# A change to a kernel

A Trainium2 kernel in raw Bass. Each change is traced through the code before it is run; then its result is given, and at the end why.

## The inputs

From the reference program:

~~~python
D_MODEL = 1024
BATCH = 1
SEQ = 1024
DEPTH = 1
CHUNK = 64
N_MEM = 256
EPS = 1e-6
GDN_HEADS = 4
GDN_DK = 128
GDN_DV = 128
CONV_K = 4
DSA_HEADS = 8
DSA_HD = 64
IDX_HEADS = 16
IDX_HD = 64
TOPK_MAX = 256
XA_HEADS = 4
XA_HD = 128
D_FF = ((8 * D_MODEL + 3 * 256 - 1) // (3 * 256)) * 256
GDN_KEY_DIM = GDN_HEADS * GDN_DK
GDN_VAL_DIM = GDN_HEADS * GDN_DV
GDN_CONV_CH = 2 * GDN_KEY_DIM + GDN_VAL_DIM
DSA_DIM = DSA_HEADS * DSA_HD
IDX_Q_DIM = IDX_HEADS * IDX_HD
IN_SPLITS = (GDN_CONV_CH, GDN_VAL_DIM, GDN_HEADS, GDN_HEADS,
             DSA_DIM, DSA_DIM, DSA_DIM, IDX_Q_DIM, IDX_HD, IDX_HEADS)
D_IN = GDN_CONV_CH + GDN_VAL_DIM + 2 * GDN_HEADS + 3 * DSA_DIM + IDX_Q_DIM + IDX_HD + IDX_HEADS
D_MIX = GDN_VAL_DIM + DSA_DIM
XA_DIM = XA_HEADS * XA_HD
kernel_name = "hybrid_gdn_dsa_memxattn_block"
_drawn_inputs = setup_inputs
def setup_inputs(seed: int = 0) -> dict:
    key = jax.random.key(seed)
    ks = jax.random.split(key, 24)
    f32 = jnp.float32
    def dense(k, fan_in, fan_out):
        return jax.random.normal(k, (DEPTH, fan_in, fan_out), f32) * fan_in ** -0.5
    def gain(k, n):
        return 1.0 + 0.02 * jax.random.normal(k, (DEPTH, n), f32)
    x = jax.random.normal(ks[0], (BATCH, SEQ, D_MODEL), f32)
    mem = jax.random.normal(ks[1], (BATCH, N_MEM, D_MODEL), f32)
    dt = jnp.exp(jax.random.uniform(ks[6], (DEPTH, GDN_HEADS), f32, np.log(1e-3), np.log(1e-1)))
    return {
        "x": x,
        "mem": mem,
        "g_mix": gain(ks[2], D_MODEL),
        "w_in": dense(ks[3], D_MODEL, D_IN),
        "conv_w": jax.random.normal(ks[4], (DEPTH, CONV_K, GDN_CONV_CH), f32) * CONV_K ** -0.5,
        "a_log": jnp.log(jax.random.uniform(ks[5], (DEPTH, GDN_HEADS), f32, 1.0, 16.0)),
        "dt_bias": dt + jnp.log(-jnp.expm1(-dt)),
        "g_gdn_out": gain(ks[7], GDN_DV),
        "g_q_dsa": gain(ks[8], DSA_HD),
        "g_k_dsa": gain(ks[9], DSA_HD),
        "w_out": dense(ks[10], D_MIX, D_MODEL),
        "g_xattn": gain(ks[11], D_MODEL),
        "g_mem": gain(ks[12], D_MODEL),
        "w_xq": dense(ks[13], D_MODEL, XA_DIM),
        "w_xkv": dense(ks[14], D_MODEL, 2 * XA_DIM),
        "g_xq": gain(ks[15], XA_HD),
        "g_xk": gain(ks[16], XA_HD),
        "w_xo": dense(ks[17], XA_DIM, D_MODEL),
        "g_ffn": gain(ks[18], D_MODEL),
        "w_gu": dense(ks[19], D_MODEL, 2 * D_FF),
        "w_down": dense(ks[20], D_FF, D_MODEL),
    }
def setup_inputs(seed=0):
    import zlib
    import numpy as np
    out = dict(_drawn_inputs(seed))
    spreads = {}
    factors = {'g_gdn_out': 6.555,
     'g_q_dsa': 8.0,
     'g_k_dsa': 8.0,
     'g_xattn': 8.0,
     'g_mem': 8.0,
     'g_xq': 8.0,
     'g_xk': 8.0,
     'g_ffn': 4.264}
    for name, (base, spread) in spreads.items():
        noise = np.random.default_rng([zlib.crc32(name.encode()), seed]).standard_normal(out[name].shape)
        drawn = base * np.exp(spread * noise) if base else spread * noise
        out[name] = __import__('jax').numpy.asarray(drawn.astype(out[name].dtype))
    for name, factor in factors.items():
        out[name] = (out[name] * factor).astype(out[name].dtype)
    return out
~~~

## The kernel

This version passes the check below. Parts that the changes do not touch are left out, as marked.

~~~python
from contextlib import ExitStack
import concourse.bass as bass
from concourse import mybir
F32 = mybir.dt.float32
F32R = mybir.dt.float32r
ALU = mybir.AluOpType
ACT = mybir.ActivationFunctionType
AX = mybir.AxisListType.X
P = 128
SEQ, D, N_MEM = 1024, 1024, 256
CHUNK = 64
KT = D // P
TT = SEQ // P
# ... lines 14 to 17 left out
SH, SD = 8, 64
# ... lines 19 to 31 left out
RING = 3
class Steps:
    def __init__(self, sem, names):
        self.sem, self.names, self.n = sem, list(names), 0
        self.at = {x: i + 1 for i, x in enumerate(self.names)}
# ... lines 37 to 43 left out
    def wait(self, eng, name, rnd=0):
# ... lines 45 to 47 left out
def build_layer(nc, x, mem, g_mix, w_in, conv_w, a_log, dt_bias, g_gdn_out, g_q_dsa, g_k_dsa, w_out,
                g_xattn, g_mem, w_xq, w_xkv, g_xq, g_xk, w_xo, g_ffn, w_gu, w_down, out):
    ctx = ExitStack()
    with ctx:
        base = (nc.sbuf_base + 63) // 64 * 64
        def at(name, shape, kb, dt=F32):
            return nc.alloc_sbuf_tensor_at(name, shape, dt, offset=base + int(kb * KB))
        def sem(name):
            return ctx.enter_context(nc.semaphore(name))
# ... lines 57 to 59 left out
        z_dram = nc.dram_tensor("z_spill", (GH, P, SEQ), F32, kind="Internal").ap()
        kv_dram = nc.dram_tensor("kv_spill", (P, 2 * 4 * N_MEM), F32, kind="Internal").ap()
        d_dram = nc.dram_tensor("dsa_spill", (12, P, SEQ), F32, kind="Internal").ap()
# ... lines 63 to 101 left out
        WR = at("WR", [P, RING, 1024], 20)
        WS = at("WS", [P, RING, 2, 1024], 32, F32R)
        HS = at("HS", [P, 2, KT, SEQ], 56, F32R)
        X = at("X", [P, TT, D], 120)
# ... lines 106 to 131 left out
        S = at("S", [P, 2, BANK], 116)
        yA = at("yA", [P, 4, SEQ], 186)
        Sl = at("Sl", [P, BANK], 202)
        vn = at("vn", [P, BANK], 204)
        zS = at("zS", [P, 4, SEQ], 152)
        qD = at("qD", [P, 4, SEQ], 100)
        kD = at("kD", [P, 4, SEQ], 136)
        sqh = at("sqh", [P, 2, BANK], 96)
        sdH = at("sdH", [P, BANK], 56)
        rsH = at("rsH", [P, BANK], 58)
        vraw = at("vraw", [P, 4, SEQ], 186)
        yB = at("yB", [P, 4, SEQ], 152)
# ... lines 144 to 149 stand in the diff
        kr = at("kr", [P, 4, N_MEM], 194)
        vr = at("vr", [P, 4, N_MEM], 198)
        gM = at("gM", [P, D], 202)
        sqk = at("sqk", [P, 4, N_MEM], 176)
        kv0 = at("kv0", [P, 2, 4 * N_MEM], 140)
        kvX = at("kvX", [P, 2, 4 * N_MEM], 192)
        qX = at("qX", [P, 4, SEQ], 168)
        sqx = at("sqx", [P, 4, SEQ], 152)
        Pb = at("Pb", [P, 2, 4 * N_MEM], 72)
        PTx = at("PTx", [P, 4, 2, BANK], 104)
# ... lines 160 to 174 left out
        N_OUT = len(units)
        units += [w_out0[k * P:(k + 1) * P, :] for k in range(8)]
        N_KV = len(units)
        units += [cols_of(w_xq0, a * P) for a in range(4)]
        N_XO = len(units)
        units += [w_xo0[k * P:(k + 1) * P, :] for k in range(4)]
        N_FF = len(units)
        PER = 6
        assert PER % RING == 0
        ups, pairs, freed = {}, {}, []
# ... lines 185 to 191 stand in the diff
        UPS_FF, PAIRS_FF = len(ups), len(pairs)
        landed = [sem(f"w_landed{i}") for i in range(RING)]
        landed_at, have = [], [0] * RING
        for n in range(N_FF):
            have[n % RING] += 32 if n == 0 else 16
            landed_at.append(have[n % RING])
        w_hi = sem("w_hi")
# ... lines 199 to 204 stand in the diff
        x_in = [sem(f"x_in{i}") for i in range(4)]
        row_in = sem("row_in")
        gB_in = sem("gB_in")
        met = sem("met")
        meetings = [0, 0, 0]
        def meet(i, eng):
            meetings[i] += 1
            eng.drain().then_inc(met, 1)
            eng.wait_ge(met, 3 * meetings[i])
        a_chain, d_chain, p_chain = sem("act_chain"), sem("dve_chain"), sem("pool_chain")
# ... lines 215 to 219 left out
        class Norm:
            def __init__(self, tag, X, n, dst, ready, nb=4):
                self.X, self.n, self.dst, self.ready, self.nb = X, n, dst, ready, nb
# ... lines 223 to 230 left out
        def norm_act(act, m, after=None):
            def evac(t):
                for j in range(2):
                    act.wait_ge(m.tr, 2 * t + j + 1)
                    act.activation(dst_of(m, 0, t, j), blocks(m.bank(t, j)), ACT.Copy).then_inc(m.hi, 1)
            for t in range(m.n):
# ... lines 237 to 239 left out
                act.activation(junk[:, t % 2, :], m.X[:, t, :], ACT.Square,
# ... lines 241 to 246 left out
                if after:
                    after(t)
            evac(m.n - 1)
        def norm_dve_lo(dve, m, t):
            for j in range(2):
                dve.wait_ge(m.hi, 2 * t + j + 1)
                dve.tensor_tensor(dst_of(m, 1, t, j), blocks(m.bank(t, j)),
                                  dst_of(m, 0, t, j).bitcast(F32), ALU.subtract).then_inc(m.lo, 1)
        def norm_dve_tile(dve, m, t, g_count):
# ... lines 256 to 262 left out
            dve.scalar_tensor_tensor(xn[:, t % 2, :], m.X[:, t, :], rs[:, t:t + 1], gB[:, :],
# ... lines 264 to 282 left out
        def up_pe(pe, n, src, width, ncol=P, between=None):
# ... lines 284 to 287 left out
            for half, (c, w) in enumerate(chunks(width)):
                acc = ps[0:ncol, 2 * (m % 2) + half, 0:w]
                for k in range(KT):
                    hi, lo = (WS[:, n % RING, s, k * ncol:(k + 1) * ncol] for s in (0, 1))
                    pe.matmul(acc, lo, src[:, 0, k, c:c + w], start=(k == 0), stop=False)
                    pe.matmul(acc, hi, src[:, 1, k, c:c + w], start=False, stop=False)
                    mm = pe.matmul(acc, hi, src[:, 0, k, c:c + w], start=False, stop=(k == KT - 1))
                    if between and half * KT + k + 1 < HALVES * KT:
                        between(half * KT + k)
            mm.then_inc(unit_done, 1)
        def up_bank(n, half):
            return ps[:, 2 * (ups[n] % 2) + half, :]
        def down_pe(pe, slots, split, blk, lhs, ready, after=None):
            for r in range(4):
                for s in range(2):
                    if r == 0:
                        pe.wait_ge(w_split, split - 1 + s)
                    if r % 2 == 0:
# ... lines 306 to 311 stand in the diff
                        xhi, xlo = lhs(s, t)
                        acc = ps[:, 4 + q, :]
                        pe.matmul(acc, xlo, whi, start=(s == 0), stop=False)
                        pe.matmul(acc, xhi, wlo, start=False, stop=False)
# ... lines 316 to 328 stand in the diff
                if after and h:
                    after(t)
        small_ev = sem("small_evac")
        wba_tr, wba_ev = sem("wba_tr"), sem("wba_ev")
        qi_hi = sem("qi_hi")
        qi_lo = sem("qi_lo")
        dots_out, relu_out, acc_out = sem("dots_out"), sem("relu_out"), sem("score_acc")
        entries = [(a, j, t, c, w) for a in range(8) for j in range(2) for t in range(TT) if (t + 1) * P > TOPK
                   for c, w in chunks((t + 1) * P)]
        PER_A = len(entries) // 8
# ... lines 339 to 344 left out
        norm1 = Norm("n1", X, TT, HS, lambda e, t: e.wait_ge(x_in[t // 2], 16), 2)
# ... lines 346 to 350 left out
        norm2 = Norm("n2", X, TT, HS, lambda e, t: e.wait_ge(down_add, 16 * 3 + 2 * t + 2), 2)
        norm3 = Norm("n3", X, TT, HS, lambda e, t: e.wait_ge(down_add, 16 * 5 + 2 * t + 2), 2)
# ... lines 353 to 362 left out
        gl = steps("gdn_pool", ["gM", "gU", "bM", "A", "Q", "X0", "T0"] + [f"X{s}" for s in LV])
# ... lines 364 to 376 left out
        lg, Lw, ex, rcp, nrm = (sem("dsa_" + x) for x in ("lg", "L", "exp", "r", "norm"))
        ptr, pta, ptd, pvd, dyb = (sem("dsa_" + x) for x in ("ptr", "pt_act", "pt_dve", "pv", "y"))
        duos = [(t, a) for q in range(TT // 2) for a in range(SH // 2) for t in (q, TT - 1 - q)]
        pt0 = [0]
        for t, a in duos:
            pt0.append(pt0[-1] + 2 * len(chunks((t + 1) * P)))
        def pt_banks(i):
            t = duos[i][0]
            per = chunks((t + 1) * P)
            return [(pt0[i] + hp * len(per) + k, hp, c, w) for hp in range(2) for k, (c, w) in enumerate(per)]
        def pt_bank(m):
            return (4, 5, 7)[m % 3]
        def pt_free(eng, m):
            if m % 2 == 0:
                eng.wait_ge(pta, m // 2 + 1)
# ... lines 392 to 398 stand in the diff
        x0p = steps("xq_pe", [f"st{u}" for u in range(4)])
        x0a = steps("xq_act", [f"sq{u}" for u in range(4)] + ["sd"])
        x0d = steps("xq_dve", ["rs"])
        x_max = sem("xa_rawmax")
        xlg, xmx, xex, xr, xpn, xptr, xpte = (sem("xa_" + x) for x in ("lg", "max", "exp", "r", "pn", "ptr", "pt"))
        xo_, xohi, xolo = sem("xa_o"), sem("xa_ohi"), sem("xa_olo")
        f_sil, f_prod, f_hi, f_lo = sem("ff_silu"), sem("ff_prod"), sem("ff_hi"), sem("ff_lo")
        f_half = sem("ff_half")
        out_sem = sem("out_stored")
        def bc(ap, shape):
# ... lines 409 to 415 left out
        def gdn_order(prep, scan_v, scan_s, dsa):
            for part in PREP:
                prep(0, part)
            for c in range(SEQ // CHUNK):
                parts = PREP[4 * (c % 4):4 * (c % 4) + 4] if c // 4 < 3 else []
                scan_v(c)
                for part in parts[:2]:
                    prep(c // 4 + 1, part)
                if 2 * (c - 12) in DSA_PARTS:
                    dsa(*DSA_PARTS[2 * (c - 12)])
                scan_s(c)
                for part in parts[2:]:
# ... lines 428 to 434 stand in the diff
            def load(n, view=None, split_at=None):
                if n >= RING:
                    sp.wait_ge(w_split, n + 1 - RING)
                slot = n % RING
                if n == 0:
                    for c, w, d in ((C_IK, 80, 0), (C_B, 8, 80)):
                        sp.dma_start(WR[:, 0, 0:KT * N_SMALL].rearrange("p (k c) -> p k c", c=N_SMALL)[:, :, d:d + w],
                                     cols_of(w_in0, c, w)).then_inc(landed[0], 16)
                elif N_OUT <= n < N_KV or n >= N_XO:
                    sp.dma_start(WR[:, slot, :], units[n]).then_inc(landed[slot], 16)
                else:
                    sp.dma_start(WR[:, slot, :].rearrange("p (k c) -> p k c", c=P), units[n]).then_inc(landed[slot], 16)
            xv = x[0].rearrange("(t p) d -> p t d", p=P)
# ... lines 448 to 454 left out
            for i in range(4):
                sp.dma_start(X[:, 2 * i:2 * i + 2, :], xv[:, 2 * i:2 * i + 2, :]).then_inc(x_in[i], 16)
# ... lines 457 to 466 left out
            for n in range(RING):
# ... lines 468 to 470 left out
            for n in range(RING, RING + 2):
# ... lines 472 to 475 left out
            for n in range(RING + 2, N_OUT + 2 * RING):
                load(n)
            sp.wait_ge(kv_out, 16)
            for s in spilled:
                sp.wait_ge(s, 16 * 8)
            sp.wait_ge(met, 3 * MEET_MIX)
            back = d_dram.rearrange("(i u) p c -> i p u c", u=4)
            sp.dma_start(vraw[:, :, :], back[2]).then_inc(qk_in[2], 16)
            gp.wait(sp, "w1", 3)
            sp.dma_start(kD[:, :, :], back[1]).then_inc(qk_in[1], 16)
            sp.dma_start(qD[:, :, :], back[0]).then_inc(qk_in[0], 16)
# ... lines 487 to 495 stand in the diff
            sp.wait_ge(norm2.xn, TT)
            sp.dma_start(gB[:, :], g_ffn[0:1, :].to_broadcast([P, D])).then_inc(gB_in, 16)
            for n in range(N_KV + 2 * RING, N_FF):
                load(n)
            with sp.Fori(0, FFG) as g:
                for j in range(PER):
                    slot = (N_FF + j) % RING
                    sp.wait_ge(w_split, g * PER + (N_FF + j + 1 - RING))
                    if j < 4:
                        c = g * 256 + (j // 2) * P + (j % 2) * D_FF
# ... lines 506 to 509 left out
            for t in range(TT):
                sp.wait_ge(down_add, 16 * (PAIRS_FF + FFG - 1) + 2 * t + 2)
                sp.dma_start(out[0, t * P:(t + 1) * P, :], X[:, t, :]).then_inc(out_sem, 16)
            sp.wait_ge(out_sem, 16 * TT)
        @block.gpsimd
        def _(pool):
# ... lines 516 to 530 left out
            step(pool.memset(Ublk[:, :], 1.0))
            pool.drain().then_inc(consts, 1)
            def split(n_split, slot, land, free, cols):
                pool.wait_ge(landed[slot], land)
                if free is not None:
                    pool.wait_ge(free[0], free[1])
                hi, lo, w = WS[:, slot, 0, 0:cols], WS[:, slot, 1, 0:cols], WR[:, slot, 0:cols]
                pool.tensor_tensor(hi, w, bc(zero1[:, 0:1], [P, cols]), ALU.add).then_inc(w_hi, 1)
                pool.wait_ge(w_hi, n_split + 1)
                pool.tensor_tensor(lo, w, hi.bitcast(F32), ALU.subtract).then_inc(w_split, 1)
            def split_of(n):
# ... lines 542 to 548 stand in the diff
            select(Ublk[:, :], [[1, P]], 0, -1)
            step(pool.memset(Ublk[0:CHUNK, CHUNK:P], 0.0))
            select(Mblk[:, :], [[-1, P]], -1, 1)
            step(pool.memset(Mblk[CHUNK:P, 0:CHUNK], 0.0))
            step(pool.memset(onesw[:, 31:32], 1.0))
            pool.memset(half_ones[0:CHUNK, 0:P], 1.0)
            pool.memset(half_ones[CHUNK:P, P:2 * P], 1.0)
            pool.memset(blkw[0:CHUNK, 30:31], 1.0)
            pool.memset(blkw[CHUNK:P, 31:32], 1.0)
            for r in (0, CHUNK):
                rows = slice(r, r + CHUNK)
                for dst, src in ((Us, Ublk), (Ms, Mblk), (I64, ident)):
                    pool.tensor_copy(dst[rows, :], src[rows, r:r + CHUNK])
# ... lines 562 to 571 left out
            for n in range(RING, N_OUT + RING):
# ... lines 573 to 577 left out
            def prep(b, part):
                B = b % 2
                if part == "in":
# ... lines 581 to 585 left out
                    for dst, by, m, name in ((gMU[:, 0, :], gdec, Ms, "gM"), (gMU[:, 1, :], gdec, Us, "gU"),
                                             (Xm[:, :], beta, Ms, "bM")):
                        if b == 0 and name == "gM":
                            pool.wait_ge(met, 3 * MEET_MIX)
                        gl.mark(pool.tensor_tensor(v8(dst), bc(by[:, 8 * b:8 * b + 8].unsqueeze(2), [P, 8, CHUNK]),
                                                   mask_of(m[:, :]), ALU.mult), name, b)
                elif part == "mask":
# ... lines 593 to 600 left out
                    gl.mark(pool.tensor_tensor(v8(Tm[:, :]), mask_of(I64[:, :]), v8(Xm[:, :]), ALU.subtract), "T0", b)
                elif part[0] == "z" or part == "decay":
# ... lines 603 to 609 left out
                    gl.mark(pool.tensor_tensor(v8(gam[:, s % 2, :]), v8(Am[:, :]),
                                               mask_of(Lev[:, s * CHUNK:(s + 1) * CHUNK]), ALU.mult), f"X{s}", b)
# ... lines 612 to 620 left out
            for i, (t, a) in enumerate(duos):
                for hp in range(2):
                    j = 2 * i + hp
                    pool.wait_ge(rcp, j + 1)
                    p = L[:, i % 3, hp, 0:(t + 1) * P]
                    pool.tensor_tensor(p, p, bc(sm8[:, 16 + j % 8:17 + j % 8], [P, (t + 1) * P]), ALU.mult).then_inc(nrm, 1)
            for n in range(N_OUT + RING, N_FF):
                split_of(n)
            land0 = [have[i] for i in range(RING)]
            with pool.Fori(0, FFG) as g:
                for j in range(PER):
                    slot = (N_FF + j) % RING
# ... lines 633 to 639 stand in the diff
                    split(g * PER + (N_FF + j), slot, g * 32 + (have[slot] + 16 * (1 + j // RING)), free, 1024)
        def tap(u, k):
            return cols_t[:, k * 12 + u:k * 12 + u + 1]
        gO, gK, gXQ, gXK, gXKQ = (cols_t[:, c:c + 1] for c in (48, 50, 54, 52, 55))
        def wcol(c0, n):
            return wba[:, :].rearrange("p (t c) -> p t c", c=24)[:, :, c0:c0 + n]
        def th(t, c0=0):
            return t[:, c0:c0 + 32].rearrange("p (t h) -> p t h", h=4)
        def rows_of(c):
            r0 = CHUNK * (c % 2)
            return c // 4, slice(r0, r0 + CHUNK), r0, 4 * ((c % 4) // 2)
        @block.tensor
        def _(pe):
# ... lines 653 to 660 left out
            for a in range(8):
# ... lines 662 to 666 left out
                for k in range(KT):
                    mm = pe.matmul(ps[:, 4 + a % 4, 0:N_MEM], KW[:, a % 2, k * P:(k + 1) * P], MT[:, k, :],
                                   start=(k == 0), stop=(k == KT - 1))
                mm.then_inc(kv_done, 1)
            pe.wait_ge(norm1.lo, 2 * TT)
            up_pe(pe, 0, HS, SEQ, N_SMALL)
# ... lines 673 to 683 left out
            up_pe(pe, 1, HS, SEQ)
# ... lines 685 to 698 left out
            up_pe(pe, 2, HS, SEQ)
# ... lines 700 to 702 left out
            for a in range(8):
# ... lines 704 to 713 left out
                steps_k = HALVES * KT - 1
# ... lines 715 to 717 left out
                up_pe(pe, a + 3, HS, SEQ, between=between)
            for u in range(2, 12):
                up_pe(pe, N_QKV + u, HS, SEQ)
# ... lines 721 to 726 left out
            for v in range(16):
                up_pe(pe, N_Z + v, HS, SEQ)
# ... lines 729 to 748 left out
            meet(0, pe)
# ... lines 750 to 755 left out
            def prep(b, part):
                B = b % 2
                if part == "in":
# ... lines 759 to 761 left out
                    for src, b0 in ((4, 0), (8, 2)):
                        for tl in range(2):
                            tok = slice((2 * b + tl) * P, (2 * b + tl + 1) * P)
                            for h in range(4):
                                mm = pe.transpose(ps[:, b0 + tl, h * P:(h + 1) * P], QKV[:, src + h, tok], ident[:, :])
                            gp.mark(mm, ("k" if src == 4 else "v") + str(tl), b)
                elif part == "gq":
                    gd.wait(pe, "kd1", b)
                    def gq(bank, src):
                        def fn(ul, par, r):
                            c0 = (2 * b + ul // 4) * P + par * CHUNK
                            c = slice(c0, c0 + CHUNK)
                            return pe.matmul(ps[r, bank, ul * CHUNK:(ul + 1) * CHUNK], QKV[:, 4 + ul % 4, c],
                                             QKV[:, src + ul % 4, c], start=True, stop=True)
# ... lines 776 to 782 left out
                elif part == "decay":
# ... lines 784 to 790 left out
                elif part == "x0":
# ... lines 792 to 795 left out
                elif part[0] in "yz":
# ... lines 797 to 801 left out
                    if part[0] == "y":
                        gl.wait(pe, f"X{s}", b)
# ... lines 804 to 812 left out
                elif part == "w":
# ... lines 814 to 861 left out
            def dsa(part, e0, e1):
                for e in range(e0, e1):
                    u, src, half = half_unit(e)
# ... lines 865 to 870 left out
                    elif part == "bc":
# ... lines 872 to 880 left out
            meet(0, pe)
# ... lines 882 to 895 left out
            meet(0, pe)
            def logits(i):
                t, a = duos[i]
# ... lines 899 to 901 left out
                for k, (c, w) in enumerate(per):
                    for hp in range(2):
# ... lines 904 to 906 left out
                        if k == len(per) - 1:
                            mm.then_inc(lg, 1)
# ... lines 909 to 917 left out
            def values(i):
                t, a = duos[i]
                for m in (pt0[i + 1] - 2, pt0[i + 1] - 1):
                    pt_free(pe, m)
                if i % 4 == 0 and i:
                    pe.wait_ge(dyb, i // 4)
# ... lines 924 to 927 left out
                        mm = pe.matmul(ps[SD * hp:SD * (hp + 1), 6, y], vtok[:, k, h * SD:(h + 1) * SD],
                                       PT[:, i % 2, hp, k * P:(k + 1) * P], start=(k == 0), stop=(k == t))
                mm.then_inc(pvd, 1)
            N = len(duos)
            logits(0)
            logits(1)
            for i in range(N):
                if i + 2 < N:
                    logits(i + 2)
                probs_tr(i)
# ... lines 938 to 944 stand in the diff
                        norm_pe_tile(pe, m, t)
                return after
            def norm_after(m):
                for t in range(5, TT):
                    norm_pe_tile(pe, m, t)
                pe.wait_ge(m.lo, 2 * TT)
# ... lines 951 to 957 stand in the diff
                x0a.wait(pe, f"sq{u}")
                for t in range(TT):
                    mm = pe.matmul(ps[:, 4, u * TT + t:u * TT + t + 1], sqx[:, u, t * P:(t + 1) * P],
                                   ones1[:, 0:1], start=True, stop=True)
                x0p.mark(mm, f"st{u}")
            for u in range(4):
                up_pe(pe, N_KV + u, HS, SEQ)
                if u:
                    xq_sums(u - 1)
            pe.wait_ge(up_freed, ups[N_XO - 1] + 1)
# ... lines 968 to 978 left out
            for t in range(TT):
# ... lines 980 to 991 left out
                if t % 4 == 3:
                    g = t // 4
                    pe.wait_ge(xpte, 2 * t + 2)
                    for h in range(4):
                        i = 4 * g + h
                        if i >= 2:
                            pe.wait_ge(xolo, i - 1)
                        for mt in range(2):
                            mm = pe.matmul(ps[:, 6 + i % 2, :], kvX[:, 1, mt * BANK + h * P:mt * BANK + (h + 1) * P], PTx[:, h, mt, :],
                                           start=(mt == 0), stop=(mt == 1))
# ... lines 1002 to 1014 stand in the diff
                    pe.wait_ge(w_split, g * PER + (N_FF + j + 1))
                    if j % 2 == 0:
                        pe.wait_ge(f_sil, g * 4 + (2 * (j // 2) + 1))
                    else:
                        pe.wait_ge(f_prod, g * 4 + (2 * (j // 2) + 1))
                    for half in range(HALVES):
                        c = slice(half * BANK, (half + 1) * BANK)
                        for k in range(KT):
                            hi, lo = (WS[:, slot, s, k * P:(k + 1) * P] for s in (0, 1))
                            pe.matmul(ps[:, b0 + half, :], lo, HS[:, 0, k, c], start=(k == 0), stop=False)
                            pe.matmul(ps[:, b0 + half, :], hi, HS[:, 1, k, c], start=False, stop=False)
                            mm = pe.matmul(ps[:, b0 + half, :], hi, HS[:, 0, k, c], start=False, stop=(k == KT - 1))
                        mm.then_inc(f_half, 1)
                down_pe(pe, [(N_FF + 4) % RING, (N_FF + 5) % RING], g * PER + (N_FF + 6), g * 16 + 16 * PAIRS_FF,
# ... lines 1029 to 1031 left out
        def _(act):
# ... lines 1033 to 1041 left out
            def mem_act(t):
                if t == 0:
                    for i in range(4):
                        act.wait_ge(nm_tr, i + 1)
                        act.activation(MT[:, 4 * (i % 2):4 * (i % 2) + 4, (i // 2) * P:(i // 2 + 1) * P], blocks(4 + i),
                                       ACT.Copy).then_inc(nm_ev, 1)
                if t >= 2:
                    kv_act(t - 2)
            def kv_act(a):
                act.wait_ge(kv_done, a + 1)
                act.activation((kr if a < 4 else vr)[:, a % 4, :], ps[:, 4 + a % 4, 0:N_MEM], ACT.Copy).then_inc(kv_ev, 1)
# ... lines 1053 to 1058 left out
            act.wait_ge(unit_done, 1)
            for half in range(HALVES):
                c = slice(half * BANK, (half + 1) * BANK)
                act.activation(wT[0:24, c], ps[64:88, half, :], ACT.Copy)
                for r in (0, SD):
                    ins = act.activation(kI[r:r + SD, 0, c], ps[0:SD, half, :], ACT.Copy)
# ... lines 1065 to 1067 left out
            for mt in range(2):
                xkp.wait(act, f"v{mt}")
                xka.mark(act.activation(kv0[:, 1, mt * BANK:(mt + 1) * BANK], ps[:, 4 + mt, :], ACT.Copy), f"v{mt}")
            def queries(a):
                act.wait_ge(unit_done, a + 2)
                if a >= 2:
                    act.wait_ge(dots_out, (a - 1) * PER_A)
                for half in range(HALVES):
                    for j in range(2):
                        r = slice(SD * j, SD * j + SD)
                        ins = act.activation(qI[r, a % 2, j, half * BANK:(half + 1) * BANK],
                                             up_bank(a + 1, half)[r, :], ACT.Copy)
# ... lines 1080 to 1083 left out
            act.activation(wcol(0, IH), w4[:, :, 0:IH], ACT.Copy, scale=IH ** -0.5 * SD ** -0.5).then_inc(wba_ev, 1)
            act.activation(wcol(IH, 8), w4[:, :, IH:24], ACT.Copy).then_inc(wba_ev, 1)
            act.wait_ge(cols_ev, 1)
            act.activation(cols_t[:, 0:53], ps[:, 5, 0:53], ACT.Copy)
            for h in range(SH):
                r = slice(SD * (h % 2), SD * (h % 2 + 1))
                act.activation(cols_t[r, 56 + h // 2:57 + h // 2], ps[r, 5, 49:50], ACT.Copy, scale=SD ** -0.5 * 2.0 ** (h + 1))
            act.activation(cols_t[:, 54:55], ps[:, 5, 51:52], ACT.Copy, scale=GD ** -0.5).then_inc(cols_sb, 1)
# ... lines 1092 to 1105 left out
            for u in range(12):
                n = N_QKV + u
                act.wait_ge(unit_done, ups[n] + 1)
                if u >= 2:
                    act.wait_ge(conv_ev, u - 1)
                act.activation(raw[:, u % 2, 3:3 + BANK], up_bank(n, 0), ACT.Copy)
                act.activation(raw[:, u % 2, 3 + BANK:3 + SEQ], up_bank(n, 1), ACT.Copy).then_inc(up_freed, 1)
# ... lines 1113 to 1125 left out
            for v in range(16):
                n = N_Z + v
                act.wait_ge(unit_done, ups[n] + 1)
                if v >= 2:
                    act.wait_ge(spilled[v % 2], 16 * (v // 2))
                for half in range(HALVES):
                    ins = act.activation(cacc[:, v % 2, half * BANK:(half + 1) * BANK], up_bank(n, half),
                                         ACT.Silu if v < 4 else ACT.Copy)
# ... lines 1134 to 1148 left out
            meet(1, act)
            def prep(b, part):
# ... lines 1151 to 1157 left out
                elif part == "decay":
# ... lines 1159 to 1162 left out
                elif part[0] == "y":
                    gp.wait(act, part, b)
                    ga.mark(act.activation(Ym[:, :], ps[:, 0, :], ACT.Copy), part, b)
                elif part == "w":
                    if b >= 2:
                        sp_.wait(act, "o", 4 * (b - 1) - 1)
                    for j in range(2):
                        gp.wait(act, f"w{j}", b)
                        ga.mark(act.activation(wTt[:, B, j * BANK:(j + 1) * BANK], ps[:, 2 + j, :], ACT.Copy),
# ... lines 1172 to 1184 left out
            def dsa(part, e0, e1):
                if part == "on":
                    o_rms(0, 0, T_ON)
                elif part == "sq":
                    for e in range(e0, e1):
                        u, src, half = half_unit(e)
# ... lines 1191 to 1194 left out
                        d0a.mark(act.activation(sqh[:, e % 2, :], src, ACT.Square), f"sq{e}")
                elif part == "sd":
# ... lines 1197 to 1199 left out
            def scan_v(c):
                r = rows_of(c)[1]
                sp_.wait(act, "v", c)
                sa_.mark(act.activation(vn[r, :], ps[r, 4, :], ACT.Copy), "vn", c)
                if c and c % 2 == 0:
                    squares(c // 2 - 1)
            def scan_s(c):
# ... lines 1207 to 1210 left out
                sa_.mark(act.activation(QKV[r, 0:4, t * P:(t + 1) * P],
                                        ps[r, 5, :].rearrange("p (h c) -> p h c", c=P), ACT.Copy), "ot", c)
# ... lines 1213 to 1215 left out
            meet(1, act)
            for t in range(TT):
                act.wait_ge(v_tr, t + 1)
                act.activation(vtok[:, t, :], ps[:, 6 + t % 2, :], ACT.Copy).then_inc(v_ev, 1)
            meet(1, act)
            def exp_of(i, hp):
                t = duos[i][0]
# ... lines 1223 to 1226 left out
                               accum_out=sm8[:, 8 + j % 8:9 + j % 8]).then_inc(ex, 1)
            def pt_act(i, hp):
                for m, own, c, w in pt_banks(i):
                    if own == hp and m % 2 == 0:
                        act.wait_ge(ptr, m + 1)
                        if i >= 2:
                            act.wait_ge(pvd, i - 1)
                        act.activation(PT[:, i % 2, hp, c:c + w], ps[:, pt_bank(m), 0:w], ACT.Copy).then_inc(pta, 1)
            def y_of(g):
                q, a = duos[4 * g]
# ... lines 1237 to 1242 stand in the diff
                    if 2 <= i < N + 2:
                        pt_act(i - 2, hp)
                    if i < N:
# ... lines 1246 to 1255 stand in the diff
                act.wait_ge(unit_done, ups[n] + 1)
                act.activation(qX[:, u, 0:BANK], up_bank(n, 0), ACT.Copy)
                act.activation(qX[:, u, BANK:SEQ], up_bank(n, 1), ACT.Copy).then_inc(up_freed, 1)
                act.wait_ge(up_freed, ups[n] + 1)
                x0a.mark(act.activation(sqx[:, u, :], qX[:, u, :], ACT.Square), f"sq{u}")
            x0p.wait(act, "st3")
            x0a.mark(act.activation(sd[:, 0:32], ps[:, 4, 0:32], ACT.Sqrt, bias=eps_t[:, 0:1], scale=1.0 / GD), "sd")
            def xprobs(t):
                act.wait_ge(xmx, t + 1)
                if t >= 2:
# ... lines 1266 to 1273 left out
            for t in range(TT):
# ... lines 1275 to 1278 left out
                for j in range(2):
                    act.wait_ge(xptr, 2 * t + j + 1)
                    act.activation(PTx[:, 2 * j:2 * j + 2, :, (t % 4) * P:(t % 4 + 1) * P],
                                   ps[:, 4 + j, :].rearrange("p (h m c) -> p h m c", h=2, c=P), ACT.Copy).then_inc(xpte, 1)
                if t % 4 == 3:
                    for h in range(4):
                        i = t - 3 + h
                        act.wait_ge(xo_, i + 1)
                        act.activation(HS[:, 0, h, (t // 4) * BANK:(t // 4 + 1) * BANK], ps[:, 6 + i % 2, :],
                                       ACT.Copy).then_inc(xohi, 1)
            norm_act(act, norm3)
            for s in (f_sil, f_hi):
                act.sem_inc(s, 1)
            with act.Fori(0, FFG) as g:
                for f in range(2):
                    act.wait_ge(f_prod, g * 4 + (2 * f + 1))
                    for half in range(HALVES):
                        c = slice(half * BANK, (half + 1) * BANK)
                        act.wait_ge(f_half, g * 8 + (4 * f + half + 2))
                        act.activation(sil[:, c], ps[:, half, :], ACT.Silu).then_inc(f_sil, 1)
                    act.wait_ge(down_out, g * 16 + 16 * PAIRS_FF)
                    for half in range(HALVES):
                        c = slice(half * BANK, (half + 1) * BANK)
                        act.wait_ge(f_prod, g * 4 + (2 * f + half + 2))
                        act.activation(AS[:, f, 0, c], prod[:, c], ACT.Copy).then_inc(f_hi, 1)
        @block.vector
        def _(dve):
# ... lines 1306 to 1316 left out
            for half in range(HALVES):
                dve.wait_ge(small_ev, half + 1)
                c = slice(half * BANK, (half + 1) * BANK)
                for r in (0, SD):
                    ins = dve.tensor_tensor(kI[r:r + SD, 1, c], ps[0:SD, half, :], kI[0:SD, 0, c].bitcast(F32),
                                            ALU.subtract)
            ins.then_inc(up_freed, 1)
            def queries_lo(a):
                for half in range(HALVES):
                    c = slice(half * BANK, (half + 1) * BANK)
                    dve.wait_ge(qi_hi, 2 * a + half + 1)
                    for j in range(2):
                        r, o = slice(SD * j, SD * j + SD), slice(SD * (1 - j), SD * (2 - j))
                        ins = dve.tensor_tensor(qI[o, a % 2, j, c], up_bank(a + 1, half)[r, :],
                                                qI[r, a % 2, j, c].bitcast(F32), ALU.subtract)
                ins.then_inc(qi_lo, 1)
                dve.wait_ge(qi_lo, a + 1)
                dve.sem_inc(up_freed, 1)
# ... lines 1335 to 1362 left out
            def top_rounds(count):
                for i in range(taken[0], min(taken[0] + count, len(PAIRS) * ROUNDS)):
# ... lines 1365 to 1392 left out
                    g0d.mark(dve.tensor_tensor(gtmp[:, 64:96], gtmp[:, 64:96], gtmp[:, 32:64], ALU.add), "sp")
# ... lines 1394 to 1418 left out
            meet(2, dve)
# ... lines 1420 to 1423 left out
            def prep(b, part):
# ... lines 1425 to 1442 left out
                elif part == "mask":
# ... lines 1444 to 1449 left out
                elif part == "decay":
# ... lines 1451 to 1457 left out
                elif part == "x0":
                    gp.wait(dve, "x0", b)
                    gd.mark(dve.tensor_tensor(v8(TTm[:, B, :]), bc(I64[:, :].unsqueeze(1), [P, 8, CHUNK]),
                                              v8(ps[:, 0, :]), ALU.subtract), "TT0", b)
                    if b:
                        top_rounds(1)
                elif part[0] == "z":
# ... lines 1465 to 1467 left out
                    gd.mark(dve.tensor_tensor(TTm[:, B, :], TTm[:, B, :], ps[:, 1, :], ALU.subtract), f"TT{s}", b)
                    if s < 5:
# ... lines 1470 to 1473 left out
                        gd.mark(dve.tensor_tensor(Tm[:, :], Tm[:, :], ps[:, 2, :], ALU.subtract), f"T{s}", b)
# ... lines 1475 to 1482 left out
                    sd_.mark(dve.tensor_tensor(new, Sl[:, :], ps[:, 6, :], ALU.add), "S", c)
                else:
                    sd_.mark(dve.tensor_copy(new, ps[:, 6, :]), "S", c)
# ... lines 1486 to 1501 left out
            def dsa(part, e0, e1):
                if part == "top":
                    top_rounds(2)
                elif part == "on":
                    top_rounds(len(PAIRS) * ROUNDS)
                    scale_o(0, 0, T_ON)
                elif part == "sq":
                    for t in range(e0 // 2, e1 // 2):
                        logit_bias(t)
                elif part == "sd":
                    d0a.wait(dve, "sd")
                    d0d.mark(dve.reciprocal(rsH[:, :], sdH[:, :]), "rs")
                elif part == "bc":
                    for e in range(e0, e1):
                        u, src, half = half_unit(e)
                        d0p.wait(dve, f"bc{e}")
                        d0d.mark(dve.scalar_tensor_tensor(src, src, gK if u < 4 else cols_t[:, 52 + u:53 + u], ps[:, e % 4, :],
                                                          ALU.mult, ALU.mult), f"n{e}")
            gdn_order(prep, scan_v, scan_s, dsa)
            meet(2, dve)
# ... lines 1522 to 1524 left out
            for t in range(TT):
                tp.wait(dve, f"tr{t}")
                td.mark(dve.scalar_tensor_tensor(yA[:, :, t * P:(t + 1) * P], blocks(t % 4), gO,
                                                 zS[:, :, t * P:(t + 1) * P], ALU.mult, ALU.mult), f"y{t}")
            meet(2, dve)
            def logits_of(i, hp):
                t, a = duos[i]
                j, n, h = 2 * i + hp, (t + 1) * P, 2 * a + hp
                dve.wait_ge(lg, j + 1)
# ... lines 1534 to 1538 left out
                                         psf[:, 2 * hp * BANK:2 * hp * BANK + n], -2.0 ** -(h + 1), -TAKEN,
                                         ALU.add, ALU.min, sm8[:, j % 8:j % 8 + 1]).then_inc(Lw, 1)
            def pt_dve(i, hp):
                for m, own, c, w in pt_banks(i):
                    if own == hp and m % 2 == 1:
                        dve.wait_ge(ptr, m + 1)
                        if i >= 2:
                            dve.wait_ge(pvd, i - 1)
                        dve.tensor_copy(PT[:, i % 2, hp, c:c + w], ps[:, pt_bank(m), 0:w]).then_inc(ptd, 1)
            def inverse(j):
                dve.wait_ge(ex, j + 1)
# ... lines 1550 to 1555 stand in the diff
                    for hp in range(2):
                        logits_of(i, hp)
                for hp in range(2):
                    if i >= 2:
# ... lines 1560 to 1566 stand in the diff
                        norm_dve_tile(dve, m, t - 2, g_count)
                return after
            def norm_after(m, g_count):
# ... lines 1570 to 1582 stand in the diff
            x0d.wait(dve, "rs")
            def xmax(t):
                dve.wait_ge(xlg, t + 1)
                if t >= 2:
                    dve.wait_ge(xex, 4 * (t - 1))
                raw_max = sm8[:, 32 + 4 * (t % 2):36 + 4 * (t % 2)]
                dve.tensor_reduce(raw_max, psf[:, 2 * (t % 2) * BANK:2 * (t % 2 + 1) * BANK].rearrange(
                    "p (h c) -> p h c", c=N_MEM), AX, ALU.max, negate=True).then_inc(x_max, 1)
                dve.wait_ge(x_max, t + 1)
                dve.tensor_tensor(sm8[:, 4 * (t % 2):4 * (t % 2) + 4], raw_max,
                                  rs[:, 0:32].rearrange("p (h t) -> p t h", t=TT)[:, t, :], ALU.mult).then_inc(xmx, 1)
            xmax(0)
            for t in range(TT):
# ... lines 1596 to 1604 left out
                if t % 4 == 3:
                    for h in range(4):
# ... lines 1607 to 1609 left out
                        dve.tensor_tensor(HS[:, 1, h, c], ps[:, 6 + i % 2, :], HS[:, 0, h, c].bitcast(F32),
                                          ALU.subtract).then_inc(xolo, 1)
            for p in range(2):
                down_dve(dve, 16 * (4 + p), after=norm_beside(norm3, 3) if p else None)
            norm_after(norm3, 3)
            for s in (f_prod, f_lo):
                dve.sem_inc(s, 1)
            with dve.Fori(0, FFG) as g:
                for f in range(2):
                    dve.wait_ge(f_hi, g * 4 + (2 * f + 1))
                    dve.wait_ge(f_lo, g * 4 + (2 * f + 1))
                    for half in range(HALVES):
                        c = slice(half * BANK, (half + 1) * BANK)
                        dve.wait_ge(f_half, g * 8 + (4 * f + half + 4))
# ... lines 1624 to 1626 left out
                        dve.tensor_tensor(AS[:, f, 1, c], prod[:, c], AS[:, f, 0, c].bitcast(F32),
                                          ALU.subtract).then_inc(f_lo, 1)
                down_dve(dve, g * 16 + 16 * PAIRS_FF)
_INS = ["x", "mem", "g_mix", "w_in", "conv_w", "a_log", "dt_bias", "g_gdn_out", "g_q_dsa", "g_k_dsa", "w_out",
        "g_xattn", "g_mem", "w_xq", "w_xkv", "g_xq", "g_xk", "w_xo", "g_ffn", "w_gu", "w_down"]
def kernel(**inputs):
# ... lines 1633 to 1637 left out
    for name in _INS:
        a = np.ascontiguousarray(inputs[name])
        arrays[f"in_{name}"] = a
        args.append(nc.dram_tensor(f"in_{name}", a.shape, mybir.dt.from_np(a.dtype), kind="ExternalInput").ap())
    out = nc.dram_tensor("out_0", (1, SEQ, D), F32, kind="ExternalOutput").ap()
# ... lines 1643 to 1645 left out
~~~

## The check

Each version is built for the chip and then run in the instruction-level simulator with its race detector on. The run must end, and the outputs must be finite and agree with the reference within bounds. A version can fail by a data race, a semaphore race, a deadlock, NaN or inf, wrong values, a read of memory that it has not written, or a refusal by the build. The simulator fills memory that was never written with NaN and refuses most reads of bytes that still belong to an earlier tile.

## Change 1, to the kernel above

~~~diff
--- before.py
+++ after.py
@@ -144,6 +144,7 @@
         vtok = at("vtok", [P, TT, BANK], 56)
         L = at("L", [P, 3, 2, SEQ], 72)
         PT = at("PT", [P, 2, 2, SEQ], 116)
+        y0lo = at("y0lo", [P, SEQ], 202, F32R)
         KW = at("KW", [P, 2, 1024], 168)
         M0 = at("M0", [P, 2, D], 176)
         MT = at("MT", [P, KT, N_MEM], 184)
@@ -185,7 +186,7 @@
         for n in range(N_FF):
             if N_OUT <= n < N_KV or n >= N_XO:
                 pairs.setdefault(n - (n - N_OUT) % 2 if n < N_KV else n - (n - N_XO) % 2, len(pairs))
-                freed.append(("pair", len(pairs)))
+                freed.append(("pair" if n not in pairs else "first", len(pairs)))
             else:
                 ups[n] = len(ups)
                 freed.append(("up", len(ups)))
@@ -199,6 +200,7 @@
         w_split = sem("w_split")
         unit_done = sem("unit_done")
         down_out = sem("down_out")
+        first_done = sem("first_of_pair_done")
         down_add = sem("down_add")
         up_freed = sem("up_freed")
         consts = sem("consts")
@@ -306,6 +308,8 @@
                         ready(s, r // 2)
                     for q in range(4):
                         t, h = (4 * r + q) // 2, q % 2
+                        if blk is None and (r, s, q) == (0, 0, 2):
+                            pe.wait_ge(dyb, len(duos) // 4)
                         if s == 0 and (r or blk is not None):
                             pe.wait_ge(down_add, (0 if blk is None else blk) + 4 * r + q - 3)
                         whi, wlo = (WS[:, slots[s], a, h * BANK:(h + 1) * BANK] for a in (0, 1))
@@ -316,13 +320,17 @@
                         mm = pe.matmul(acc, xhi, whi, start=False, stop=(s == 1))
                         if s == 1:
                             mm.then_inc(down_out, 1)
+                        elif (r, q) == (3, 3):
+                            mm.then_inc(first_done, 1)
                 if after:
                     after(r)
         def down_dve(dve, blk, first=False, after=None):
             for o in range(16):
                 t, h = o // 2, o % 2
                 dve.wait_ge(down_out, blk + o + 1)
-                if not first:
+                if first:
+                    dve.wait_ge(x_in[t // 2], 32)
+                else:
                     dve.wait_ge(down_add, blk + o - 15)
                 xs = X[:, t, h * BANK:(h + 1) * BANK]
                 dve.tensor_tensor(xs, xs, ps[:, 4 + o % 4, :], ALU.add).then_inc(down_add, 1)
@@ -392,7 +400,10 @@
             else:
                 eng.wait_ge(ptd, m // 2 + 1)
         hs_hi, hs_lo = sem("hs_hi"), sem("hs_lo")
-        xr_in = sem("x_again")
+        YS = [(10, None), (11, 12), (13, 14), (0, 1), (2, 3), (4, 5), (6, 7), (8, 9)]
+        def y_part(k, part):
+            i = YS[k][part]
+            return y0lo[:, :] if i is None else HS[:, i // KT, i % KT, :]
         xkp = steps("xk_pe", ["stat", "v0", "v1", "bc0", "bc1"])
         xka = steps("xk_act", ["sq", "sd", "v0", "v1"])
         xkd = steps("xk_dve", ["rs", "n0", "n1"])
@@ -428,7 +439,7 @@
                     prep(c // 4 + 1, part)
                 if 2 * (c - 12) + 1 in DSA_PARTS:
                     dsa(*DSA_PARTS[2 * (c - 12) + 1])
-        MEET_MIX, MEET_DSA = 1, 4
+        MEET_MIX = 1
         block = ctx.enter_context(nc.Block())
         @block.sync
         def _(sp):
@@ -487,9 +498,14 @@
             sp.dma_start(zS[:, :, :], z_dram.rearrange("u p c -> p u c")).then_inc(z_in, 16)
             ta.wait(sp, f"q{TT - 1}")
             sp.dma_start(gB[:, :], g_xattn[0:1, :].to_broadcast([P, D])).then_inc(gB_in, 16)
-            sp.wait_ge(met, 3 * MEET_DSA)
-            sp.dma_start(X[:, :, :], xv).then_inc(xr_in, 16)
+            sp.wait_ge(lg, 2 * len(duos))
+            for i in (2, 3):
+                sp.dma_start(X[:, 2 * i:2 * i + 2, :], xv[:, 2 * i:2 * i + 2, :]).then_inc(x_in[i], 16)
+            sp.wait_ge(pvd, len(duos))
+            for i in (0, 1):
+                sp.dma_start(X[:, 2 * i:2 * i + 2, :], xv[:, 2 * i:2 * i + 2, :]).then_inc(x_in[i], 16)
             sp.wait_ge(hs_lo, 4)
+            sp.wait_ge(down_out, 16)
             sp.dma_start(kvX[:, :, :].rearrange("p a c -> p (a c)"), kv_dram[:, :]).then_inc(kv_in, 16)
             for n in range(N_OUT + 2 * RING, N_KV + 2 * RING):
                 load(n)
@@ -542,7 +558,7 @@
                 free = None
                 if n >= RING:
                     kind, count = freed[n - RING]
-                    free = (unit_done, count) if kind == "up" else (down_out, 16 * count)
+                    free = {"up": (unit_done, count), "first": (first_done, count), "pair": (down_out, 16 * count)}[kind]
                 split(n, n % RING, landed_at[n], free, KT * N_SMALL if n == 0 else 1024)
             for n in range(RING):
                 split_of(n)
@@ -633,7 +649,9 @@
                     if j == 0:
                         pool.wait_ge(down_out, g * 16 + 16 * (PAIRS_FF - 1))
                         free = (f_half, g * 8 + 1)
-                    elif j < RING:
+                    elif j == 1:
+                        free = (first_done, g + PAIRS_FF)
+                    elif j == 2:
                         free = (down_out, g * 16 + 16 * PAIRS_FF)
                     else:
                         free = (f_half, g * 8 + (2 * (j - RING + 1) + 1))
@@ -938,7 +956,6 @@
                 if i:
                     values(i - 1)
             values(N - 1)
-            meet(0, pe)
             def norm_beside(m):
                 def after(r):
                     for t in ((), (0,), (1, 2), (3, 4))[r]:
@@ -951,7 +968,7 @@
             for p in range(4):
                 n = N_OUT + 2 * p
                 down_pe(pe, [n % RING, (n + 1) % RING], n + 2, 16 * p if p else None,
-                        lambda s, t: [HS[:, a, 2 * p + s, t * P:(t + 1) * P] for a in (0, 1)],
+                        lambda s, t: [y_part(2 * p + s, a)[:, t * P:(t + 1) * P] for a in (0, 1)],
                         lambda s, half: pe.wait_ge(hs_lo, 2 * p + s + 1), norm_beside(norm2) if p == 3 else None)
             norm_after(norm2)
             def xq_sums(u):
@@ -1002,13 +1019,13 @@
                         mm.then_inc(xo_, 1)
             pe.wait_ge(xpte, 2 * TT)
             pe.wait_ge(xolo, 8)
+            pe.sem_inc(f_half, 1)
             for p in range(2):
                 n = N_XO + 2 * p
                 down_pe(pe, [n % RING, (n + 1) % RING], n + 2, 16 * (4 + p),
                         lambda s, t: [HS[:, a, 2 * p + s, t * P:(t + 1) * P] for a in (0, 1)],
                         lambda s, half: None, norm_beside(norm3) if p else None)
             norm_after(norm3)
-            pe.sem_inc(f_half, 1)
             with pe.Fori(0, FFG) as g:
                 for j in range(4):
                     slot, b0 = (N_FF + j) % RING, 2 * (j % 2)
@@ -1237,6 +1254,9 @@
                 act.wait_ge(pvd, 4 * g + 4)
                 act.activation(yB[:, a:a + 2, :].rearrange("p a (t c) -> p a t c", c=P)[:, :, q:TT - q:TT - 1 - 2 * q, :],
                                ps[:, 6, :].rearrange("p (a t c) -> p a t c", a=2, c=P), ACT.Copy).then_inc(dyb, 1)
+            def y_hi(k):
+                src = yA[:, k, :] if k < 4 else yB[:, k - 4, :]
+                act.activation(y_part(k, 0), src, ACT.Copy).then_inc(hs_hi, 1)
             N = len(duos)
             for i in range(N + 3):
                 for hp in range(2):
@@ -1246,10 +1266,10 @@
                         exp_of(i, hp)
                 if i >= 6 and i % 4 == 2:
                     y_of(i // 4 - 1)
-            meet(1, act)
-            for k in range(KT):
-                src = yA[:, k, :] if k < 4 else yB[:, k - 4, :]
-                act.activation(HS[:, 0, k, :], src, ACT.Copy).then_inc(hs_hi, 1)
+                if i in (N // 2, N):
+                    y_hi(i // N)
+            for k in range(2, KT):
+                y_hi(k)
             norm_act(act, norm2)
             for u in range(4):
                 n = N_KV + u
@@ -1550,6 +1570,10 @@
                 if j >= 8:
                     dve.wait_ge(nrm, j - 7)
                 dve.reciprocal(sm8[:, 16 + j % 8:17 + j % 8], sm8[:, 8 + j % 8:9 + j % 8]).then_inc(rcp, 1)
+            def y_lo(k):
+                src = yA[:, k, :] if k < 4 else yB[:, k - 4, :]
+                dve.wait_ge(hs_hi, k + 1)
+                dve.tensor_tensor(y_part(k, 1), src, y_part(k, 0).bitcast(F32), ALU.subtract).then_inc(hs_lo, 1)
             N = len(duos)
             for i in range(N + 2):
                 if i < N:
@@ -1560,7 +1584,8 @@
                         pt_dve(i - 2, hp)
                     if i < N:
                         inverse(2 * i + hp)
-            meet(2, dve)
+                if i in (N // 2, N):
+                    y_lo(i // N)
             def norm_beside(m, g_count):
                 def after(t):
                     if t >= 2:
@@ -1570,13 +1595,11 @@
                 for t in (TT - 2, TT - 1):
                     norm_dve_tile(dve, m, t, g_count)
                 norm_dve_lo(dve, m, TT - 1)
-            for k in range(KT):
-                src = yA[:, k, :] if k < 4 else yB[:, k - 4, :]
-                dve.wait_ge(hs_hi, k + 1)
-                dve.tensor_tensor(HS[:, 1, k, :], src, HS[:, 0, k, :].bitcast(F32), ALU.subtract).then_inc(hs_lo, 1)
-            dve.wait_ge(xr_in, 16)
+            def y_lo_beside(t):
+                if t + 2 < KT:
+                    y_lo(t + 2)
             for p in range(4):
-                down_dve(dve, 16 * p, first=(p == 0), after=norm_beside(norm2, 2) if p == 3 else None)
+                down_dve(dve, 16 * p, first=(p == 0), after=y_lo_beside if p == 0 else norm_beside(norm2, 2) if p == 3 else None)
             norm_after(norm2, 2)
             x0a.wait(dve, "sd")
             x0d.mark(dve.reciprocal(rs[:, 0:32], sd[:, 0:32]), "rs")
~~~

### Trace

1. The hunks, in order.
   - `y0lo`: new, 4 KiB at 202 KB, F32R.
   - `freed`: the first unit of a pair gets its own kind; new `first_done`.
   - `down_pe`: `dyb` wait before bank 6, increment of `first_done`.
   - `down_dve`: the first pass waits for `x_in[t // 2]` at 32.
   - `xr_in` goes; `YS` and `y_part` place the y parts.
   - `MEET_DSA` goes; SP reloads X in four parts, and gains a `down_out` wait before kvX.
   - `split_of` and the Pool loop use `first_done`.
   - PE: last `meet(0, pe)` removed, lhs through `y_part`, `sem_inc(f_half)` moved earlier.
   - ACT: `y_hi` at i = 16 and 32, the rest after the loop; `meet(1, act)` removed.
   - DVE: `y_lo` likewise, with k = 2..7 inside the first `down_dve`; `meet(2, dve)` removed.

2. Placement. HS piece i lies at 56+4i KB. k=0: 96..100 and 202..206. k=1: 100..108. k=2: 108..116. k=3, 4: 56..72. k=5..7: 72..96. So k=1, 2 cover qD (100..116), k=3, 4 cover vtok (56..72), and k=5..7 cover L (72..96). Piece 10 covers sqh and y0lo covers Sl and vn, which the printed code uses only in the GDN phase, before the meets that remain. Hidden buffers cannot be judged.

3. Are qD reads over when k=1 is written? `duos` has 4·4·2 = 32 entries. DVE at i=32 has passed `dve.wait_ge(lg, j + 1)` with j = 63, so all logits are done. ACT at i=32 has passed pt_act(30), whose `ptr` count comes from PE after logits(31), and matmuls complete in program order. Closed for both engines.

4. Are vtok and L free for k=3..7? The last y_of is at i=34, `y_of(34 // 4 - 1)` = y_of(7), which does `act.wait_ge(pvd, 4 * g + 4)`, that is 32. All value matmuls, and the transposes before them, are done. DVE follows through `hs_hi`. Closed.

5. X reload. Parts 2 and 3 are 136..152, which is kD, behind lg = 64. Parts 0 and 1 are 120..136, over PT (116..132), behind pvd = 32. Each `x_in[i]` goes 16 to 32, and DVE waits 32 for tiles 2i and 2i+1. The old waits at 16 lie in norm1, long before. Closed.

6. PSUM in the first down pass: banks 4 to 7. Banks 4, 5, 7 were P-transpose banks. values(31) waits `pt_free` on the last two m, one even and one odd, so both evacuators have finished. Bank 6 was read by y_of; `pe.wait_ge(dyb, len(duos) // 4)` waits 8 before q = 2. Closed.

7. Could y_hi and y_lo deadlock? At i=16 DVE waits hs_hi 1 after inverse(33), which needs ex 34; ACT supplies both at i=16. At i=32, DVE's pt_dve(30) precedes y_lo(1), and ACT's pt_act(30) precedes y_hi(1). Pair 0 needs hs_lo 1 and 2 only, both from the loop. `y_lo_beside` gives k = 2..7 after t = 0..5, and pair 1 needs 3 and 4. No cycle.

8. `first_done`. `setdefault` keys on the first unit of a pair, so `n not in pairs` is false for it and the count is p+1. PE increments at s=0, r=3, q=3, the last use of that slot. In the loop j=1 reuses the slot of j=4, the first down unit of the trip before; its count is g + PAIRS_FF. With g=0 that is 6 and unit N_FF-2, the first of the last pair. Closed. `f_half` moved earlier lets j=0 at g=0 start after down_out 80, the end of the pair that used that slot. Closed.

9. kvX is 192..200, over yA units 1 to 3; hs_lo 4 covers their reads. norm2 beside pair 3 writes column tile t of HS, while pair 3 reads pieces 6 to 9 at the same column t; `norm2` waits for down_add of that tile first. Closed.

10. Now the waits that left with `meet(1, act)`. `meet` ran `eng.drain().then_inc(met, 1)` and `eng.wait_ge(met, ...)`. What did it order on ACT itself? y_of writes yB with ACT: `act.activation(yB[:, a:a + 2, :]...).then_inc(dyb, 1)`. y_hi reads yB with ACT: `src = yA[:, k, :] if k < 4 else yB[:, k - 4, :]`. Does ACT wait for `dyb` between them?

11. By trips. y_of(6) has duos[24] = (3, 0), so it writes yB units 0 and 1. values(28) on PE waits `dyb` at 28//4 = 7, and y_of(7) waits pvd 32, so y_of(6) is ordered before all that follows on ACT. k=4 and 5 are safe.
   y_of(7) has duos[28] = (3, 2): it writes yB units 2 and 3, columns of t = 3 and 4. It is issued at i=34, where neither pt_act (34 < 34 is false) nor exp_of runs. Next come y_hi(2), y_hi(3), y_hi(4), y_hi(5), y_hi(6). y_hi holds two statements, neither a wait. y_hi(6) and y_hi(7) read yB units 2 and 3.

12. Does the queue order them? The Trainium skill's VectorE page says that a same-engine read after write is not made safe by the pipeline drain, that a ScalarE accumulator result was read stale the same way, and that AWS's compiler treats such a pair as needing a semaphore. It also says that one intervening DVE op removed the stale read on the chip, so with four 1024-column activations between, real stale data is unlikely. That is timing, not an ordering by a semaphore.
   The kernel waits on its own increments elsewhere: ACT does `act.wait_ge(up_freed, ups[n] + 1)` before squaring the qX it wrote, DVE waits `x_max`, and `down_dve` waits `down_add` at blk + o - 15 for an X block written sixteen adds earlier. That last wait shows the distance is not relied on.

13. Does another path order y_of(7) before y_hi(6)? The only printed waiter for dyb = 8 is PE in `down_pe`, and ACT waits nothing from PE before norm_act. DVE y_lo(6) waits hs_hi 7, an increment of y_hi(6), not `dyb`. No path is found.

14. Weighing. Slots, counters, PSUM banks and the X reload all close. What stays is the removed ACT meeting: ACT writes yB units 2 and 3 in y_of(7) and reads them in y_hi(6) and y_hi(7), with no drain and no wait on `dyb`. The pair exists on every schedule, so a detector that follows semaphores should report a data race. Values would probably be right. The remaining doubt is whether the detector accepts ACT's queue order over four intervening instructions.

Verdict before the run: it fails with a data race (chance of passing: 22 in 100).

### Result

The version failed with a data race.

~~~text
RaceCondition: Single-core race (core 0)
READ(yB_121) without proper synchronization with prior op WRITE(yB_121) which is Activation instruction #620, but this READ is only synchronized with Activation instructions through #619.
Prior Instruction I-9640 : ACT Activation wait:S[dsa_pv]>=32 out=[dt.float32@yB_121_set+2432:[[4096, 128], [1024, 2], [1, 256]]] in=[dt.float32@ps_set+3072:[[4096, 128], [1, 512]], 0, 1, 0] func=ActivationFunctionType.Copy  update:S[dsa_y]++1
Current Instruction I-9645 : ACT Activation out=[dt.float32r@HS_82_set+6144:[[16384, 128], [1, 1024]]] in=[dt.float32@yB_121_set+2048:[[4096, 128], [1, 1024]], 0, 1, 0] func=ActivationFunctionType.Copy  update:S[hs_hi]++1
~~~

## Trying a fix

Steps 10 to 14 found this. The prior write, #620, is `y_of(7)`: `dsa_pv` at 32, update `dsa_y`. The read with `hs_hi` is `y_hi(6)`, yB unit 2. ACT is known synchronized only through #619. A wait on `dyb` at 8 must stand between them.

~~~diff
--- before.py
+++ after.py
@@ -1269,4 +1269,5 @@
                 if i in (N // 2, N):
                     y_hi(i // N)
+            act.wait_ge(dyb, N // 4)
             for k in range(2, KT):
                 y_hi(k)
~~~

N is 32, so the wait asks for 8, which only the completion of `y_of(7)` supplies; that instruction is already issued on ACT and needs only `pvd` at 32. So no cycle arises, and `y_hi(6)`, `y_hi(7)` and, through `hs_hi`, the DVE reads are ordered. `y_hi(0)` and `y_hi(1)` read yA, closed by an earlier meeting. The remaining risk is a hidden buffer that the removed meetings also guarded. Chance of passing: 85 in 100.

The patched version passed the check.

The pass confirms that the missing wait was the only fault the check found; the patched version was not run on a chip. The patch cures the fault. It stands earlier than needed: `y_hi(2)` and `y_hi(3)` read yA, and the yB units that `y_hi(4)` and `y_hi(5)` read were ordered already, so a wait before `y_hi(6)` would serve. It takes back no part of the change.

## Why change 1 failed

A read on the same engine needs a wait or an explicit drain that proves the write complete; the check's message says that proper synchronization is missing, and the Trainium skill's VectorE page says the compiler treats such a pair as needing a semaphore. The wait may be, for example, on the write's own increment, on a later drain's increment, or on another engine's increment that is itself ordered after the write. Before the change, `meet(1, act)` supplied it with a drain and a wait on `met`. Whether a chip would read stale data across four intervening ACT copies is unclear: the page measured DVE pairs and a ScalarE accumulator output.

The trace in hindsight. The forecast before the run was right, and by the real cause; steps 10 to 13 decided it and hold. Step 2 left hidden buffers unjudged, and step 9 rests partly on norm code that is left out; the patched version's pass supports the closings of steps 3 to 9 in the simulator only. Step 14's doubt, whether queue order over four instructions is accepted, is settled: the detector does not accept it.

To carry over. When a change removes a meeting that drained an engine, list that engine's own earlier writes which its later instructions read, and check that each such read is still ordered after the write's completion. A wait on the write's own increment does this, and so does a path through another engine, as for `y_of(6)`. Check the orders that the meeting gave between engines as well.
